# Two-layer modulated transformer with attention, convolution branches and feed-forward network

A Trainium2 kernel in raw Bass, and a series of changes to it. Each change is traced through the code, then its result is given.

The kernel keeps the transposed activations in `X` and runs two layers: modulated normalisation, attention with rotary tables, a convolution branch and a short convolution, gated branches, a mixing product and a feed-forward network. TensorE forms each large product from high and rest parts of its operands and leaves it in one of the two `G` slots, while `M` and `O` hold small transposes, statistics and attention outputs. ScalarE loads modulation weights, takes squares, exponentials and the high parts; VectorE takes rests, maxima, scalings and convolution taps; GpSimd makes the weights' rest parts; the sync queue brings in weight units. Every engine runs its own program, and counted semaphores order them: `s_tile` and `s_free` for the `G` slots, `s_pt`, `s_ph` and `s_pl` for the transposed probabilities in `M`, and `s_adt` for modulation tiles.

## The inputs

The reference program's inputs, by name, type and shape:

~~~text
x: float32 [1, 512, 1024]
c: float32 [1, 1024]
ctx: float32 [1, 256, 1024]
c_ctx: float32 [1024]
w_ada: float32 [2, 1024, 6144]
b_ada: float32 [2, 6144]
w_in: float32 [2, 1024, 6400]
q_norm: float32 [2, 64]
k_norm: float32 [2, 64]
w_attn_o: float32 [2, 512, 1024]
conf_dw_w: float32 [2, 31, 512]
conf_dw_b: float32 [2, 512]
conf_ln_g: float32 [2, 512]
conf_ln_b: float32 [2, 512]
w_conf_out: float32 [2, 512, 1024]
sc_dw_w: float32 [2, 3, 512]
w_sc_out: float32 [2, 512, 1024]
w_mix_out: float32 [2, 1024, 1024]
w_ffn_in: float32 [2, 1024, 5632]
w_ffn_out: float32 [2, 2816, 1024]
~~~

## The kernel

This version passes the check below. Parts that the changes do not touch are left out, as marked.

~~~python
import numpy as np
import concourse.bass as bass
from concourse import mybir
F32, F32R = mybir.dt.float32, mybir.dt.float32r
ALU, ACT, AX = mybir.AluOpType, mybir.ActivationFunctionType, mybir.AxisListType
DEPTH, D, S, LC = 2, 1024, 512, 256
T = S + LC
KD = D // 128
HD, NH, NKV = 64, 8, 2
ATT, KVW = NH * HD, NKV * HD
CW = D // 2
KC = CW // 128
TAPS, SC_TAPS = 31, 3
PAD = TAPS // 2
FFN = 2816
OFF_K, OFF_V, OFF_CONF = ATT, ATT + KVW, ATT + 2 * KVW
OFF_SC = OFF_CONF + 2 * CW
OFF_GATE = OFF_SC + 3 * CW
IN_WIDTH = OFF_GATE + 3 * D
N_MOD = 6
EPS = 1e-6
ROPE_THETA, GRID_W = 10000.0, 64
MT = N_MOD * KD
PARTS = [6, 6, 6, 4]
SEGS = [[(0, S, 0), (S, LC, 1)], [(0, S, 0)]]
WIDTH = [T, S]
GAP = 2 * PAD
CONV_W = [T + GAP, S]
R_CB = 0
R_LG = R_CB + DEPTH * KC
R_LB = R_LG + DEPTH * KC
R_SC = R_LB + DEPTH * KC
R_QN = R_SC + DEPTH * SC_TAPS * KC
R_KN = R_QN + DEPTH
R_C = R_KN + DEPTH
PAR_ROWS = R_C + 2 * KD
CONV_ROWS = TAPS * KC
LOOPS = True
def ctok(c):
    return c if c < S else c + GAP
class Plan:
    def __init__(self):
        self.unit, self.tile, self.last = {}, {}, []
        u = t = 0
        self.tile["load"] = 0
        t += KD
        for l in range(DEPTH):
            phases = [("qkv", [1] * 6), ("conf", [1] * 8), ("att", None)]
            phases += [(("branch", 0), [1, 1, 2] * 4), ("sc", [1] * 12)]
# ... lines 50 to 53 left out
            for name, tiles in phases:
                self.unit[l, name], self.tile[l, name] = u, t
                if name == "att":
                    t += len(steps(l))
                    continue
                for n in tiles:
                    t += n
                    u += 1
                    self.last.append(t)
            assert u % 2 == 0 and t % 2 == 0
        self.tile["store"] = t
        self.units = u
# ... lines 66 to 70 left out
def steps(l):
    return [(g, i, q0 + 128 * j, k0, nk, c0 + 2 * j + g)
            for i, q0, nq, k0, nk, c0 in batches(l) for g in range(NKV) for j in range(nq // 128)]
ADA_FIRST = 2 * KD
ADA_PHASES = [("branch", 0), "sc", ("branch", 2), ("branch", 1), "mix", ("up", 0), ("up", 1)]
ADA_UNITS = [12, 12, 12, 12, KD, 2 * PARTS[0], 2 * PARTS[1]]
ADA_BASE = {ph: sum(ADA_UNITS[:i]) for i, ph in enumerate(ADA_PHASES)}
assert sum(ADA_UNITS) == DEPTH * MT - ADA_FIRST
def loop(eng, n, body):
    if LOOPS and n > 2:
        with eng.Fori(0, n) as i:
            body(i)
# ... lines 83 to 85 left out
def build(nc, A, out):
# ... lines 87 to 89 left out
    def region(name, size):
        at[name] = base + sum(sizes.values())
        sizes[name] = size
    sizes = {}
    region("X", KD * T * 4)
    region("H", KD * T * 8)
    region("AS", KC * T * 8)
    region("CF", KC * T * 8)
    region("DD", KD * T * 4)
    region("EE", 19200)
    region("RAW", 2 * 4096)
    region("WHL", 2 * 8192)
    region("GS", 2 * T * 4)
    region("CONST", 14400)
    def sb(name, shape, dt, where, off=0):
        return nc.alloc_sbuf_tensor_at(name, shape, dt, offset=at[where] + off)
    X = sb("x_T", [128, KD, T], F32, "X")
    H = sb("h_parts", [128, 2, KD, T], F32R, "H")
    ada = sb("ada_weights", [128, ADA_FIRST // 2, KD, 256], F32, "H")
    Q = sb("q_parts", [128, 2, KC, T], F32R, "AS")
    SCO = sb("shortconv_parts", [128, 2, KC, T], F32R, "AS")
    hpad = sb("conf_padded", [128, KC, T + 2 * GAP], F32, "CF")
    CF = sb("conf_parts", [128, 2, KC, T], F32R, "CF")
    ln_sum = sb("ln_sum", [128, T + GAP], F32, "CF")
    ln_sq = sb("ln_square", [128, 2, T + GAP], F32, "CF", 3200)
    sig = sb("ln_sigmoid", [128, 2, T + GAP], F32, "CF", 9600)
    merged = sb("merged", [128, KD, T], F32, "DD")
    xin = sb("x_rows", [128, T // 128, D], F32, "DD")
    qraw = sb("q_raw", [128, 4, T], F32, "DD")
    qsq = sb("q_square", [128, T], F32, "DD", 16 * T)
    qspread = sb("q_inverse_spread", [128, T // 128, 2, HD], F32, "DD", 20 * T)
    qrot = sb("q_rotated", [128, S], F32, "DD", 24 * T)
    rope = sb("rope_tables", [128, 2, S], F32, "DD", 24 * T + 4 * S)
    heads_raw = sb("heads_unscaled", [128, KC, T], F32, "AS", 4 * KC * T)
    PT = sb("probs_T_parts", [128, 2, 2, T // 128, 256], F32R, "DD")
    U = sb("hidden_parts", [128, 2 * PARTS[0], 2, T], F32R, "AS")
    K = sb("k_parts", [128, 2, T], F32R, "EE")
    V = sb("v_parts", [128, 2, T // 128, 128], F32R, "EE", 8 * T)
    P = sb("probs", [128, 2, T], F32, "EE", 16 * T)
# ... lines 129 to 133 left out
    SQ = sb("x_square", [128, 2, T], F32, "EE")
    SSQ = sb("sum_square", [128, T], F32, "EE", 8 * T)
    HT = sb("h_scaled", [128, 2, T], F32, "EE", 12 * T)
# ... lines 137 to 139 left out
    WHL = sb("w_parts", [128, 2, 2, 1024], F32R, "WHL")
    GS = sb("gates", [128, 2, T], F32, "GS")
    pspread = sb("prob_scale_spread", [128, 8, HD], F32, "GS")
    used = [0]
    def const(name, shape):
        t_ = sb(name, shape, F32, "CONST", used[0])
        used[0] += -(-4 * int(np.prod(shape[1:])) // 32) * 32
        return t_
    ident = const("identity", [128, 128])
    swap = const("rope_swap", [128, 128])
    ones = const("ones", [128, 1])
    heads = const("head_columns", [128, 2])
    eps = const("eps", [128, 1])
    bada = const("modulation_bias", [128, DEPTH, MT])
    par = const("parameters", [128, PAR_ROWS])
    cw = const("conv_taps", [128, DEPTH, CONV_ROWS])
    qg = const("head_gains", [128, DEPTH, 2])
    csil = const("silu_c", [128, KD, 2])
    sgc = const("sigmoid_c", [128, 2, KD])
    mods = const("modulation", [128, DEPTH, MT, 2])
    adaw = const("ada_tile_weights", [128, KD, 128])
    sd = const("deviation", [128, 2, 12])
    rs = const("inverse_deviation", [128, 2, 12])
    nmax = const("minus_max", [128, 4])
    psums = const("prob_sums", [128, 48])
    pinv = const("prob_scales", [128, 48])
    assert used[0] <= sizes["CONST"] and at["CONST"] + used[0] <= nc.sbuf_usable_end
    G = nc.alloc_psum_tensor("tiles", [128, 2, 1024], F32)
    M = nc.alloc_psum_tensor("small_wide", [128, 1024], F32)
    O = nc.alloc_psum_tensor("small_pair", [128, 2, 512], F32)
    sem = nc.alloc_semaphore
    s_const, s_in, s_par, s_rope = sem("constants_in"), sem("rows_in"), sem("parameter_rows_in"), sem("rope_in")
    s_ada = [sem(f"ada_in_{i}") for i in range(ADA_FIRST // 2)]
    s_w = [sem(f"raw_in_{i}") for i in range(2)]
    s_out = sem("out_stored")
    s_set = sem("constants_set")
    s_part, s_parc, s_qg = sem("parameters_transposed"), sem("parameters_copied"), sem("gains_scaled")
    s_sgc, s_csil = sem("sigmoid_c_done"), sem("silu_c_done")
    s_adw, s_mt = sem("ada_tile_in"), sem("modulation_tile_done")
    s_adt, s_mod = sem("ada_tile_done"), sem("modulation_steps")
    s_hi, s_lo = sem("w_high_done"), sem("w_rest_done")
    s_tile = sem("tile_done")
    s_free = [sem(f"tile_read_out_{i}") for i in range(2)]
    s_sq, s_ssq = sem("square_done"), sem("square_summed")
    s_stat, s_sd, s_rc, s_inv, s_spread = (sem("statistic_done"), sem("deviation_done"), sem("reciprocal_done"),
                                           sem("inverse_done"), sem("spread_done"))
    s_ht, s_hh, s_h = sem("h_scaled_done"), sem("h_high_done"), sem("h_parts_done")
    s_qsq, s_qn, s_rot, s_qr = sem("q_square_done"), sem("q_scaled"), sem("q_rotation_done"), sem("q_rope_steps")
    s_qh, s_q, s_vh = sem("q_high_done"), sem("q_parts_done"), sem("v_high_done")
    s_nm = sem("minus_max_done")
    s_pt = [sem(f"probs_transposed_{i}") for i in range(2)]
    s_ph = [sem(f"probs_T_high_done_{i}") for i in range(2)]
    s_pl = [sem(f"probs_T_parts_done_{i}") for i in range(2)]
    s_o, s_oc = sem("heads_done"), sem("heads_copied")
    s_pr, s_pi, s_ps = sem("prob_reciprocal_done"), sem("prob_scale_done"), sem("prob_scale_spread_done")
# ... lines 195 to 202 left out
    def f(ap):
        return ap.bitcast(F32)
    def read_out(eng, t, slot):
        eng.wait_ge(s_free[slot], t - slot + 2)
    def ada_tile(n):
        m = n + ADA_FIRST
        return (0, m) if isinstance(n, int) and m < MT else (1, m - MT)
    def ada_number(l, phase, q):
        return ADA_BASE[phase] + q if l == 0 and phase in ADA_BASE else None
    def phase_read_out(eng, t):
        for r in range(2):
            eng.wait_ge(s_free[r], t)
    def lagging(p, lag):
        n = 0 if p - lag == 0 else p - lag - 1
        return n if p - lag == 0 or 1 <= n <= 4 else None
# ... lines 218 to 225 left out
    with nc.Block() as block:
        @block.sync
        def _(sp):
# ... lines 229 to 232 left out
            def rows(block, r, ap):
                dma(stage[r:r + ap.shape[0], block, 0:ap.shape[1]], ap).then_inc(s_par, 16)
            rows(1, R_C, A["c"][0].rearrange("(r p) -> r p", p=128))
            rows(1, R_C + KD, A["c_ctx"].rearrange("(r p) -> r p", p=128))
# ... lines 237 to 239 left out
            for half in range(2):
                for r, name in ((R_QN, "q_norm"), (R_KN, "k_norm")):
                    dma(stage[r:r + DEPTH, 1, 64 * half:64 * half + 64], A[name]).then_inc(s_par, 16)
            rows(0, 0, A["b_ada"].rearrange("l (r p) -> (l r) p", p=128))
            for l in range(DEPTH):
# ... lines 245 to 268 left out
                def conf(i):
                    unit(u + 2 * i, 0, cols(0, wi, 128 * i + OFF_CONF + CW))
                    unit(u + 2 * i + 1, 1, cols(1, wi, 128 * i + OFF_CONF))
# ... lines 272 to 299 left out
                def mix(i):
                    for r in range(2):
                        unit(u_m + 2 * i + r, r, cols(r, wm, 256 * i + 128 * r))
# ... lines 303 to 307 left out
                    def up(i, u_u=u_u, f0=f0):
                        for r in range(2):
                            unit(u_u + 2 * i + r, r, cols(r, wf, 128 * i + 128 * f0 + r * FFN))
                    loop(sp, n, up)
                    wd = A["w_ffn_out"][l][128 * f0:128 * (f0 + n), :].rearrange("(k p) n -> p k n", p=128)
                    def down(i, u_d=u_d, wd=wd):
                        for r in range(2):
                            unit(u_d + 2 * i + r, r, cols(r, wd, 256 * i + 128 * r))
# ... lines 316 to 322 left out
        def _(pe):
            def mm(o_, a, b, start=True, stop=True):
                return nc.tensor.matmul(o_, a, b, start=start, stop=stop)
            def done(ins):
                ins.then_inc(s_tile, 1)
            def take_slot(t, slot):
                if not (isinstance(t, int) and t < 2):
                    pe.wait_ge(s_free[slot], t - slot)
            def three(dst, a, b, first, last):
                mm(dst, a(0), b(0), first, False)
                mm(dst, a(0), b(1), False, False)
                return mm(dst, a(1), b(0), False, last)
            def product(slot, wslot, ks, rhs, width, before_k=None, cut=0, wn=128):
                segs = [(0, 512)] + ([(512, width)] if width > 512 else [])
                for k in range(ks):
                    if before_k:
                        before_k(k)
                    for pw, px in ((0, 0), (0, 1), (1, 0)):
                        w = WHL[:, wslot, pw, k * wn + cut:k * wn + cut + 128]
                        for a, b in segs:
                            ins = mm(G[:, slot, a:b], w, rhs(px, k, a, b),
                                     k == 0 and (pw, px) == (0, 0), k == ks - 1 and pw == 1)
                return ins
            def from_h(part, k, a, b):
                return H[:, part, k, a:b]
            pe.wait_ge(s_const, 48)
            pe.wait_ge(s_par, 16 * (11 + DEPTH))
            nc.tensor.transpose(O[:, 0, 0:DEPTH * MT], stage[0:DEPTH * MT, 0, :], ident[0:DEPTH * MT, 0:DEPTH * MT])
            nc.tensor.transpose(O[:, 0, 128:128 + PAR_ROWS], stage[0:PAR_ROWS, 1, :], ident[0:PAR_ROWS, 0:PAR_ROWS])\
                .then_inc(s_part, 1)
            for l in range(DEPTH):
                ins = nc.tensor.transpose(O[:, 1, 128 * l:128 * l + CONV_ROWS],
                                          stage[0:CONV_ROWS, 2 + l, :], ident[0:CONV_ROWS, 0:CONV_ROWS])
            ins.then_inc(s_part, 1)
            pe.wait_ge(s_in, 32)
            for i in range(KD):
                take_slot(i, i % 2)
                for t in range(T // 128):
                    ins = nc.tensor.transpose(G[:, i % 2, 128 * t:128 * t + 128],
                                              xin[:, t, 128 * i:128 * i + 128], ident[:, :])
                done(ins)
            stats, spreads, squared, normed = [0], [0], [0], [0]
            def statistic(src, width, rhs, n=1, off=lambda c: c):
                k = stats[0]
                if k:
                    pe.wait_ge(s_sd, k)
                for t in range(width // 128):
                    c = off(128 * t)
                    b = 16 * (k % 2) + n * t
                    ins = mm(O[:, 0, b:b + n], src[:, c:c + 128], rhs)
                ins.then_inc(s_stat, 1)
                stats[0] += 1
            def spread(width, n=1):
                k = spreads[0]
                pe.wait_ge(s_inv, k + 1)
                for t in range(width // 128):
                    if n == 1:
                        ins = mm(M[:, 128 * t:128 * t + 128], rs[:, k % 2, t:t + 1].to_broadcast([128, 128]), ident[:, :])
                    else:
                        ins = nc.tensor.transpose(M[:, 128 * t:128 * t + 128],
# ... lines 383 to 385 left out
            def modulation(n):
                if n is None:
                    return
                pe.wait_ge(s_adw, 16 * n + 16)
                pe.wait_ge(*((s_mod, 2) if isinstance(n, int) and n == 0 else (s_mt, n)))
                for k in range(KD):
                    ins = mm(O[:, 1, 0:2], adaw[:, k, :], csil[:, k, :], k == 0, k == KD - 1)
                ins.then_inc(s_adt, 1)
            def norm(width):
                squared[0] += KD - 1
                pe.wait_ge(s_ssq, squared[0])
                statistic(SSQ, width, ones[:, :])
                spread(width)
            def h_ready(k):
                pe.wait_ge(s_h, normed[0] + k + 1)
            pe.wait_ge(s_set, 2)
            for l in range(DEPTH):
                W = WIDTH[l]
                norm(T)
                if l == 0:
                    pe.wait_ge(s_csil, 1)
                    for m in range(ADA_FIRST):
                        j = m // 2
                        if m % 2 == 0:
                            pe.wait_ge(s_ada[j], 16)
                        for k in range(KD):
                            ins = mm(O[:, 1, 2 * m:2 * m + 2], ada[:, j, k, 128 * (m % 2):128 * (m % 2) + 128],
                                     csil[:, k, :], k == 0, k == KD - 1)
                        ins.then_inc(s_adt, 1)
                def qk_steps(p):
                    n = lagging(p, 1)
                    if n is not None:
                        pe.wait_ge(s_qsq, 5 * l + n + 1)
                        statistic(qsq, T if n == 0 else W, heads[:, :], n=2)
                    n = lagging(p, 2)
                    if n is not None:
                        if n == 0:
                            pe.wait_ge(s_h, normed[0])
                        else:
                            pe.wait_ge(s_qn, 5 * l + n)
                        spread(T if n == 0 else W, n=2)
                    n = lagging(p, 3)
                    if n is not None:
                        pe.wait_ge(s_qn, 5 * l + n + 1)
                        if n:
                            pe.wait_ge(s_qr, 3 * (5 * l + n))
                        mm(O[:, 1, 0:S], swap[:, :], qraw[:, n % 4, 0:S]).then_inc(s_rot, 1)
                u, t = plan.unit[l, "qkv"], plan.tile[l, "qkv"]
                for i in range(6):
# ... lines 435 to 459 left out
                def scores(i):
                    g, tile, q0, k0, nk, c = st_[i]
                    r = slice(64 * g, 64 * g + 64)
                    take_slot(t + i, i % 2)
                    for a, b in ([(0, 512), (512, 768)] if nk == T else [(512, 768)]):
                        ins = three(G[:, i % 2, a:b], lambda part: Q[r, part, tile, q0:q0 + 128],
                                    lambda part: K[r, part, a:b], True, True)
                    done(ins)
                def turn(i):
                    g, tile, q0, k0, nk, c = st_[i]
                    read_out(pe, t + i, i % 2)
                    for half, kts in ((0, range(4)), (1, range(4, T // 128))):
                        if k0 > 128 * kts[0]:
                            continue
                        if half == 0:
                            pe.wait_ge(s_pl[0], S // 128 * NH * l + i)
                            if spread_[0]:
                                pe.wait_ge(s_os, spread_[0])
                        else:
                            pe.wait_ge(s_pl[1], s0 + i)
                        for kt in kts:
                            cols_ = slice(128 * kt, 128 * kt + 128)
                            ins = nc.tensor.transpose(M[:, cols_], P[:, i % 2, cols_], ident[:, :])
                        ins.then_inc(s_pt[half], 1)
                def values(j):
                    g, tile, q0, k0, nk, c = st_[2 * j]
                    pe.wait_ge(s_pl[1], s0 + 2 * j + 2)
                    if s0 // 2 + j >= 2:
                        pe.wait_ge(s_oc, s0 // 2 + j - 1)
                    kts = range(k0 // 128, (k0 + nk) // 128)
                    for kt in kts:
                        ins = three(O[:, j % 2, 0:256], lambda part: V[:, part, kt, :],
                                    lambda part: PT[:, j % 2, part, kt, :], kt == kts[0], kt == kts[-1])
                    ins.then_inc(s_o, 1)
                def spread_scales(n):
                    pe.wait_ge(s_pi, b0 + n + 1)
                    pe.wait_ge(s_pl[0], S // 128 * NH * l + min(ends[n] + 3, S // 128 * NH))
                    if b0 + n:
                        pe.wait_ge(s_os, b0 + n)
                    for j in range(bt[n][2] // 128):
                        ins = nc.tensor.transpose(M[:, 128 * j:128 * j + 128],
                                                  pspread[:, 2 * j:2 * j + 2].rearrange("p h d -> p (h d)"), ident[:, :])
                    ins.then_inc(s_ps, 1)
                    spread_[0] = b0 + n + 1
                spread_ = [0]
                pe.wait_ge(s_q, 5 * (l + 1))
                read_out(pe, plan.tile[l, "qkv"] + 1, 1)
                scores(0)
                for i in range(len(st_) + 4):
                    if i + 1 < len(st_):
                        scores(i + 1)
                    if i % 2 == 1 and 3 <= i <= len(st_) + 1:
                        values((i - 3) // 2)
                    if i - 3 in ends:
                        spread_scales(ends.index(i - 3))
                    if i < len(st_):
                        turn(i)
                pe.wait_ge(s_oc, (s0 + len(st_)) // 2)
                def branch(b, i):
                    u, t = plan.unit[l, ("branch", b)] + 3 * i, plan.tile[l, ("branch", b)] + 4 * i
                    Y = (Q, CF, SCO)[b]
                    for n in range(2):
                        pe.wait_ge(s_lo, u + n + 1)
                        take_slot(t + n, n)
                        done(product(n, (i + n) % 2, KD, from_h, W))
                        modulation(ada_number(l, ("branch", b), 3 * i + n))
                    pe.wait_ge(s_lo, u + 3)
                    if i == 0:
                        pe.wait_ge(*((s_ol, b0 + len(bt)), (s_ll, KC * (l + 1)), (s_scl, KC * (l + 1)))[b])
                    for n in range(2):
                        take_slot(t + 2 + n, n)
# ... lines 531 to 585 left out
        def _(pool):
# ... lines 587 to 592 left out
            def rests(phase, n):
                u = plan.unit[l, phase] + 2
                def turn(i):
                    for r in range(2):
                        rest(u + 2 * i + r, r)
                loop(pool, n, turn)
            for r in range(2):
                rest(r, r)
            for l in range(DEPTH):
                W = WIDTH[l]
# ... lines 603 to 631 left out
        def _(act):
            def high(u, slot):
                act.wait_ge(s_w[slot], 16 * (u - slot) + 32)
                nc.scalar.activation(WHL[:, slot, 0, :], raw[:, slot, :], ACT.Copy).then_inc(s_hi, 1)
            def tile_and_high(t, u, slot):
                act.wait_ge(s_tile, t + 1)
                high(u + 2, slot)
            def free(ins, slot):
                ins.then_inc(s_free[slot], 2)
            stats, squares, hh = [0], [0], [0]
            def deviation(n, func, scale):
                k = stats[0]
                act.wait_ge(s_stat, k + 1)
                if k >= 2:
                    act.wait_ge(s_inv, k - 1)
                src = O[:, 0, 16 * (k % 2):16 * (k % 2) + n]
                if func == ACT.Sqrt:
                    ins = nc.scalar.activation(sd[:, k % 2, 0:n], src, func, bias=eps[:, :], scale=scale)
                else:
                    ins = nc.scalar.activation(sd[:, k % 2, 0:n], src, func, scale=scale)
                ins.then_inc(s_sd, 1)
                stats[0] += 1
            def square(i, r, t, width):
                read_out(act, t, r)
                if isinstance(i, int) and i < 3:
                    if i == 0:
                        nc.scalar.activation(SSQ[:, 0:width], X[:, 0, 0:width], ACT.Square).then_inc(s_sq, 1)
                        return
                else:
                    act.wait_ge(s_ssq, squares[0] + i - 2)
                src = X[:, bass.ds(i, 1), 0:width].rearrange("p a n -> p (a n)")
                nc.scalar.activation(SQ[:, r, 0:width], src, ACT.Square).then_inc(s_sq, 1)
            def h_high(shift, segs):
                for i in range(KD):
                    act.wait_ge(s_ht, hh[0] + i + 1)
                    for a, n, v in segs:
                        ins = nc.scalar.activation(H[:, 0, i, a:a + n], HT[:, i % 2, a:a + n], ACT.Identity,
                                                   bias=mods[:, l, shift * KD + i, v:v + 1])
                    ins.then_inc(s_hh, 1)
                hh[0] += KD
            def ada_load(n):
                la, m = ada_tile(n)
                src = A["w_ada"][la].rearrange("(k p) n -> p k n", p=128)[:, :, bass.ds(m * 128, 128)]
                act.dma_start(adaw[:, :, :], src).then_inc(s_adw, 16)
            def modulation(n, more=True):
                if n is None:
                    return
                act.wait_ge(s_adt, ADA_FIRST + 1 + n)
                la, m = ada_tile(n)
                dst = mods[:, la, bass.ds(m, 1), :].rearrange("p a v -> p (a v)")
                nc.scalar.activation(dst, O[:, 1, 0:2], ACT.Identity, bias=bada[:, la, bass.ds(m, 1)]).then_inc(s_mt, 1)
                if more:
                    ada_load(n + 1)
            act.dma_start(xin[:, 0:4, :], A["x"][0].rearrange("(t p) n -> p t n", p=128)).then_inc(s_in, 16)
            act.dma_start(xin[:, 4:6, :], A["ctx"][0].rearrange("(t p) n -> p t n", p=128)).then_inc(s_in, 16)
            w0 = A["w_ada"][0].rearrange("(k p) n -> p k n", p=128)
            act.wait_ge(s_par, 16 * (11 + DEPTH))
            for j in range(ADA_FIRST // 2):
                act.dma_start(ada[:, j], w0[:, :, 256 * j:256 * j + 256]).then_inc(s_ada[j], 16)
            act.wait_ge(s_parc, 1)
            nc.scalar.activation(sgc[:, :, :], par[:, R_C:R_C + 2 * KD].rearrange("p (v k) -> p v k", v=2),
                                 ACT.Sigmoid).then_inc(s_sgc, 1)
            ada_load(0)
            act.wait_ge(s_set, 2)
            for i in range(KD):
                square(i, i % 2, i, T)
            squares[0] += KD - 1
            deviation(T // 128, ACT.Sqrt, 1.0 / D)
            for r in range(2):
                high(r, r)
            for l in range(DEPTH):
                W, segs = WIDTH[l], SEGS[l]
                if l:
                    deviation(T // 128, ACT.Sqrt, 1.0 / D)
                act.wait_ge(*((s_mt, DEPTH * MT - ADA_FIRST) if l else (s_mod, 2)))
                h_high(0, SEGS[0])
                def qk_steps(p):
                    n = lagging(p, 1)
                    if n is not None:
                        deviation(2 * (T if n == 0 else W) // 128, ACT.Sqrt, 1.0 / HD)
                    n = lagging(p, 4)
                    if n is not None:
                        w = T if n == 0 else W
                        act.wait_ge(s_qr, 3 * (5 * l + n + 1))
                        dst = K[:, 0, 0:w] if n == 0 else Q[:, 0, n - 1, 0:w]
                        nc.scalar.activation(dst, qraw[:, n % 4, 0:w], ACT.Copy).then_inc(s_qh, 1)
# ... lines 718 to 744 left out
                def probs(i):
                    g, tile, q0, k0, nk, c = st_[i]
                    act.wait_ge(s_nm, s0 + i + 1)
                    if i >= 2:
                        act.wait_ge(s_pt[1], s0 + i - 1)
                    free(nc.scalar.activation(P[:, i % 2, k0:k0 + nk], G[:, i % 2, k0:k0 + nk], ACT.Exp,
                                              bias=nmax[:, i % 4:i % 4 + 1], accum_out=psums[:, c:c + 1]), i % 2)
                def turned(i):
                    g, tile, q0, k0, nk, c = st_[i]
                    j = i // 2
                    if j >= 2:
                        act.wait_ge(s_o, s0 // 2 + j - 1)
                    for half, (a, b) in enumerate(((0, 4), (4, T // 128))):
                        if k0 > 128 * a:
                            continue
                        act.wait_ge(s_pt[half], (s0 if half else S // 128 * NH * l) + i + 1)
                        nc.scalar.activation(PT[:, j % 2, 0, a:b, 128 * (i % 2):128 * (i % 2) + 128],
                                             M[:, 128 * a:128 * b].rearrange("p (k n) -> p k n", n=128), ACT.Copy)\
                            .then_inc(s_ph[half], 1)
                def outs(j):
                    g, tile, q0, k0, nk, c = st_[2 * j]
                    r = slice(64 * g, 64 * g + 64)
                    act.wait_ge(s_o, s0 // 2 + j + 1)
                    nc.scalar.activation(heads_raw[r, tile, q0:q0 + 256], O[r, j % 2, 0:256], ACT.Copy).then_inc(s_oc, 1)
                def batch_high(n):
                    i, q0, nq = bt[n][:3]
                    act.wait_ge(s_os, b0 + n + 1)
                    nc.scalar.activation(Q[:, 0, i, q0:q0 + nq], heads_raw[:, i, q0:q0 + nq], ACT.Copy).then_inc(s_oh, 1)
                probs(0)
                for i in range(len(st_) + 5):
                    if i + 1 < len(st_):
                        probs(i + 1)
                    if i % 2 == 0 and 4 <= i <= len(st_) + 2:
                        outs(i // 2 - 2)
                    if i - 4 in ends:
                        batch_high(ends.index(i - 4))
                    if i < len(st_):
                        turned(i)
                def branch(b, i, middle=None):
                    u, t = plan.unit[l, ("branch", b)] + 3 * i, plan.tile[l, ("branch", b)] + 4 * i
                    for n in range(2):
                        tile_and_high(t + n, u + n, (i + n) % 2)
                        if i:
                            read_out(act, t - 2 + n, n)
                        free(nc.scalar.activation(GS[:, n, 0:W], G[:, n, 0:W], ACT.Sigmoid), n)
                        modulation(ada_number(l, ("branch", b), 3 * i + n))
                    tile_and_high(t + 3, u + 2, i % 2)
# ... lines 792 to 823 left out
                for n in range(KC):
# ... lines 825 to 827 left out
                    nc.scalar.activation(sig[:, n % 2, 0:Wc], acc[:, n, 0:Wc], ACT.Sigmoid,
                                         bias=par[:, R_LB + KC * l + n:R_LB + KC * l + n + 1]).then_inc(s_lsg, 1)
                act.wait_ge(s_lv, KC * (l + 1))
                for n in range(KC):
# ... lines 832 to 842 left out
                    def turn(i, more=True):
                        for r in range(2):
                            if more:
                                tile_and_high(t + 2 * i + r, u + 2 * i + r, r)
                            if with_squares:
                                square(2 * i + r, r, t + 2 * i + r, width)
                            modulation(ada_number(l, phase, 2 * i + r))
# ... lines 850 to 880 left out
        def _(dve):
            V_ = nc.vector
            def stt(o_, a, s, b, op0, op1):
                return V_.scalar_tensor_tensor(o_, a, s, b, op0, op1)
            def free(ins, slot):
                ins.then_inc(s_free[slot], 2)
            dve.wait_ge(s_part, 1)
            V_.tensor_copy(bada[:, :, :].rearrange("p l m -> p (l m)"), O[:, 0, 0:DEPTH * MT])
            V_.tensor_copy(par[:, :], O[:, 0, 128:128 + PAR_ROWS]).then_inc(s_parc, 1)
            dve.wait_ge(s_part, 2)
            V_.tensor_copy(cw[:, :, :], O[:, 1, 0:128 * DEPTH].rearrange("p (l c) -> p l c", c=128)[:, :, 0:CONV_ROWS])\
                .then_inc(s_parc, 1)
            dve.wait_ge(s_parc, 2)
            for c in (1, 4):
                V_.tensor_scalar(bada[:, :, c * KD:(c + 1) * KD], bada[:, :, c * KD:(c + 1) * KD], 1.0, None, ALU.add)\
                    .then_inc(s_parc, 1)
            for l in range(DEPTH):
                V_.tensor_scalar(qg[:, l, 1:2], par[:, R_QN + l:R_QN + l + 1], HD ** -0.5, None, ALU.mult)
                V_.tensor_copy(qg[:, l, 0:1], par[:, R_KN + l:R_KN + l + 1]).then_inc(s_qg, 1)
            dve.wait_ge(s_sgc, 1)
            V_.tensor_tensor(csil[:, :, :].rearrange("p k v -> p v k"),
                             par[:, R_C:R_C + 2 * KD].rearrange("p (v k) -> p v k", v=2), sgc[:, :, :], ALU.mult)\
                .then_inc(s_csil, 1)
            for i in range(KD):
                dve.wait_ge(s_tile, i + 1)
# ... lines 906 to 932 left out
            def norm(scale, shift, segs, width):
                dve.wait_ge(s_spread, invs[0])
                def scaled(i):
                    if i >= 2:
                        dve.wait_ge(s_h, split[0] + i - 1)
                    for a, n, v in segs:
                        ins = stt(HT[:, i % 2, a:a + n], X[:, i, a:a + n], mods[:, l, scale * KD + i, v:v + 1],
                                  M[:, a:a + n], ALU.mult, ALU.mult)
                    ins.then_inc(s_ht, 1)
                def rests(i):
                    dve.wait_ge(s_hh, norms[0] + i + 1)
                    for a, n, v in segs:
                        ins = stt(H[:, 1, i, a:a + n], HT[:, i % 2, a:a + n], mods[:, l, shift * KD + i, v:v + 1],
                                  f(H[:, 0, i, a:a + n]), ALU.add, ALU.subtract)
                    ins.then_inc(s_h, 1)
                scaled(0)
                for i in range(KD):
                    if i + 1 < KD:
                        scaled(i + 1)
                    rests(i)
                norms[0] += KD
                split[0] += KD
# ... lines 955 to 957 left out
                def turn(i):
                    for r in range(2):
                        dve.wait_ge(s_tile, t + 2 * i + r + 1)
                        for a, n, v in segs:
                            x = X[:, bass.ds(2 * i + r, 1), a:a + n].rearrange("p a n -> p (a n)")
                            m = mods[:, l, bass.ds(2 * i + r + gate * KD, 1), v:v + 1].rearrange("p a n -> p (a n)")
                            ins = stt(x, G[:, r, a:a + n], m, x, ALU.mult, ALU.add)
                        free(ins, r)
                        if with_squares:
                            add_square(2 * i + r, r, WIDTH[l])
# ... lines 968 to 974 left out
            for l in range(DEPTH):
                W, segs, Wc = WIDTH[l], SEGS[l], CONV_W[l]
                inverse(T // 128)
                if l == 0:
                    dve.wait_ge(s_adt, ADA_FIRST)
                    dve.wait_ge(s_parc, 4)
                    for v in range(2):
                        src = O[:, 1, 0:2 * ADA_FIRST].rearrange("p (m v) -> p m v", v=2)[:, :, v]
# ... lines 983 to 985 left out
                else:
                    dve.wait_ge(s_mt, DEPTH * MT - ADA_FIRST)
                norm(1, 0, SEGS[0], T)
                dve.wait_ge(s_rope, 32 * (l + 1))
                dve.wait_ge(s_qg, DEPTH)
                def qk_steps(p):
                    n = lagging(p, 4)
                    if n is not None:
                        w = T if n == 0 else W
                        dve.wait_ge(s_qh, 5 * l + n + 1)
                        hi, lo = [K[:, part, 0:w] if n == 0 else Q[:, part, n - 1, 0:w] for part in range(2)]
                        V_.tensor_tensor(lo, qraw[:, n % 4, 0:w], f(hi), ALU.subtract).then_inc(s_q, 1)
                    n = lagging(p, 1)
                    if n is not None:
                        inverse(2 * (T if n == 0 else W) // 128, "heads")
                    n = lagging(p, 2)
                    if n is not None:
                        w = T if n == 0 else W
                        dve.wait_ge(s_spread, invs[0] - (lagging(p, 1) is not None))
                        tq = plan.tile[l, "qkv"] + (n + 1 if n else 0)
                        read_out(dve, tq, tq % 2)
                        stt(qraw[:, n % 4, 0:w], qraw[:, n % 4, 0:w], qg[:, l, (0 if n == 0 else 1):(1 if n == 0 else 2)],
                            M[:, 0:w], ALU.mult, ALU.mult).then_inc(s_qn, 1)
                    n = lagging(p, 3)
                    if n is not None:
                        q, c = qraw[:, n % 4, 0:S], 3 * (5 * l + n)
                        dve.wait_ge(s_rot, 5 * l + n + 1)
                        if c:
                            dve.wait_ge(s_qr, c)
                        V_.tensor_tensor(qrot[:, :], O[:, 1, 0:S], rope[:, 1, :], ALU.mult).then_inc(s_qr, 1)
                        V_.tensor_tensor(q, q, rope[:, 0, :], ALU.mult).then_inc(s_qr, 1)
                        dve.wait_ge(s_qr, c + 2)
                        V_.tensor_tensor(q, q, qrot[:, :], ALU.add).then_inc(s_qr, 1)
# ... lines 1019 to 1039 left out
                def maxima(i):
                    g, tile, q0, k0, nk, c = st_[i]
                    dve.wait_ge(s_tile, t + i + 1)
                    V_.tensor_reduce(nmax[:, i % 4:i % 4 + 1], G[:, i % 2, k0:k0 + nk], AX.X, ALU.max, negate=True)\
                        .then_inc(s_nm, 1)
                def turned(i):
                    g, tile, q0, k0, nk, col = st_[i]
                    j, c = i // 2, 128 * (i % 2)
                    for half, (a, b) in enumerate(((0, 4), (4, T // 128))):
                        if k0 > 128 * a:
                            continue
                        dve.wait_ge(s_ph[half], (s0 if half else S // 128 * NH * l) + i + 1)
                        V_.tensor_tensor(PT[:, j % 2, 1, a:b, c:c + 128],
                                         M[:, 128 * a:128 * b].rearrange("p (k n) -> p k n", n=128),
                                         f(PT[:, j % 2, 0, a:b, c:c + 128]), ALU.subtract).then_inc(s_pl[half], 1)
                def batch_scales(n):
                    c0, w = bt[n][5], NKV * bt[n][2] // 128
                    phase_read_out(dve, t + ends[n])
                    V_.reciprocal(pinv[:, c0:c0 + w], psums[:, c0:c0 + w]).then_inc(s_pr, 1)
                    dve.wait_ge(s_pr, b0 + n + 1)
                    if b0 + n:
                        dve.wait_ge(s_ps, b0 + n)
                    V_.tensor_copy(pspread[:, 0:w], pinv[:, c0:c0 + w].unsqueeze(2).to_broadcast([128, w, HD]))\
                        .then_inc(s_pi, 1)
                def batch_scaled(n):
                    i, q0, nq = bt[n][:3]
                    dve.wait_ge(s_ps, b0 + n + 1)
                    dve.wait_ge(s_oc, (s0 + ends[n]) // 2)
                    V_.tensor_tensor(heads_raw[:, i, q0:q0 + nq], heads_raw[:, i, q0:q0 + nq], M[:, 0:nq], ALU.mult)\
                        .then_inc(s_os, 1)
                def batch_rest(n):
                    i, q0, nq = bt[n][:3]
                    dve.wait_ge(s_oh, b0 + n + 1)
                    V_.tensor_tensor(Q[:, 1, i, q0:q0 + nq], heads_raw[:, i, q0:q0 + nq], f(Q[:, 0, i, q0:q0 + nq]),
                                     ALU.subtract).then_inc(s_ol, 1)
                maxima(0)
                for i in range(len(st_) + 6):
                    if i + 1 < len(st_):
                        maxima(i + 1)
                    for lag, what in ((0, batch_scales), (3, batch_scaled), (5, batch_rest)):
                        if i - lag in ends:
                            what(ends.index(i - lag))
                    if i < len(st_):
                        turned(i)
                def taps(j0, n):
                    def tap(i):
                        for k in range(KC):
                            step = KC * TAPS * l + KC * j0 + k + KC * i
                            dve.wait_ge(s_tap, step - KC + 1)
                            w = cw[:, l, bass.ds(i * KC + KC * j0 + k, 1)]
                            stt(acc[:, k, 0:Wc], hpad[:, k, bass.ds(i + j0, Wc)], w, acc[:, k, 0:Wc],
                                ALU.mult, ALU.add).then_inc(s_tap, 1)
                    loop(dve, n, tap)
                for k in range(KC):
                    V_.tensor_scalar(acc[:, k, 0:Wc], hpad[:, k, 0:Wc], cw[:, l, k:k + 1],
                                     par[:, R_CB + KC * l + k:R_CB + KC * l + k + 1], ALU.mult, ALU.add).then_inc(s_tap, 1)
                def branch(b, i):
                    t = plan.tile[l, ("branch", b)] + 4 * i
# ... lines 1098 to 1147 left out
                def ln_add(k, out_, in_, src):
                    V_.tensor_tensor(out_, in_, src, ALU.add).then_inc(s_ls, 1)
# ... lines 1150 to 1216 left out
_INS = ['x', 'c', 'ctx', 'c_ctx', 'w_ada', 'b_ada', 'w_in', 'q_norm', 'k_norm', 'w_attn_o', 'conf_dw_w', 'conf_dw_b',
        'conf_ln_g', 'conf_ln_b', 'w_conf_out', 'sc_dw_w', 'w_sc_out', 'w_mix_out', 'w_ffn_in', 'w_ffn_out']
def _constants():
# ... lines 1220 to 1222 left out
    angles = np.concatenate([np.tile((tok // GRID_W).astype(f32)[:, None] * freqs, 2),
                             np.tile((tok % GRID_W).astype(f32)[:, None] * freqs, 2)], axis=1)
    ang = np.tile(angles, 2).T
# ... lines 1226 to 1235 left out
def kernel(**inputs):
# ... lines 1237 to 1240 left out
    for name, a in [(n, np.ascontiguousarray(inputs[n])) for n in _INS] + list(_constants().items()):
        arrays[f"in_{name}"] = a
        aps[name] = nc.dram_tensor(f"in_{name}", a.shape, mybir.dt.from_np(a.dtype), kind="ExternalInput").ap()
    out = nc.dram_tensor("out", (1, S, D), F32, kind="ExternalOutput").ap()
# ... lines 1245 to 1247 left out
~~~

## The check

Each version is built for the chip and then run in the instruction-level simulator with its race detector on. The run must end, and the outputs must be finite and agree with the reference within bounds. A version can fail by a data race (a PSUM bank conflict among them), a semaphore race, a deadlock, NaN or inf, wrong values, a read of memory that it has not written, or a refusal by the build. The simulator fills memory that was never written with NaN and refuses most reads of bytes that still belong to an earlier tile.

## Change 1, to the kernel above

~~~diff
--- before.py
+++ after.py
@@ -105,7 +105,7 @@
         return nc.alloc_sbuf_tensor_at(name, shape, dt, offset=at[where] + off)
     X = sb("x_T", [128, KD, T], F32, "X")
     H = sb("h_parts", [128, 2, KD, T], F32R, "H")
-    ada = sb("ada_weights", [128, ADA_FIRST // 2, KD, 256], F32, "H")
+    ada = sb("ada_weights", [128, 6, KD, 256], F32, "H")
     Q = sb("q_parts", [128, 2, KC, T], F32R, "AS")
     SCO = sb("shortconv_parts", [128, 2, KC, T], F32R, "AS")
     hpad = sb("conf_padded", [128, KC, T + 2 * GAP], F32, "CF")
@@ -169,7 +169,7 @@
     O = nc.alloc_psum_tensor("small_pair", [128, 2, 512], F32)
     sem = nc.alloc_semaphore
     s_const, s_in, s_par, s_rope = sem("constants_in"), sem("rows_in"), sem("parameter_rows_in"), sem("rope_in")
-    s_ada = [sem(f"ada_in_{i}") for i in range(ADA_FIRST // 2)]
+    s_ada = [sem(f"ada_in_{i}") for i in range(6)]
     s_w = [sem(f"raw_in_{i}") for i in range(2)]
     s_out = sem("out_stored")
     s_set = sem("constants_set")
@@ -354,6 +354,15 @@
                 ins = nc.tensor.transpose(O[:, 1, 128 * l:128 * l + CONV_ROWS],
                                           stage[0:CONV_ROWS, 2 + l, :], ident[0:CONV_ROWS, 0:CONV_ROWS])
             ins.then_inc(s_part, 1)
+            pe.wait_ge(s_csil, 1)
+            for m in range(ADA_FIRST):
+                j = m // 2
+                if m % 2 == 0:
+                    pe.wait_ge(s_ada[j % 6], 16 * (j // 6 + 1))
+                for k in range(KD):
+                    ins = mm(O[:, 1, 2 * m:2 * m + 2], ada[:, j % 6, k, 128 * (m % 2):128 * (m % 2) + 128],
+                             csil[:, k, :], k == 0, k == KD - 1)
+                ins.then_inc(s_adt, 1)
             pe.wait_ge(s_in, 32)
             for i in range(KD):
                 take_slot(i, i % 2)
@@ -402,16 +411,6 @@
             for l in range(DEPTH):
                 W = WIDTH[l]
                 norm(T)
-                if l == 0:
-                    pe.wait_ge(s_csil, 1)
-                    for m in range(ADA_FIRST):
-                        j = m // 2
-                        if m % 2 == 0:
-                            pe.wait_ge(s_ada[j], 16)
-                        for k in range(KD):
-                            ins = mm(O[:, 1, 2 * m:2 * m + 2], ada[:, j, k, 128 * (m % 2):128 * (m % 2) + 128],
-                                     csil[:, k, :], k == 0, k == KD - 1)
-                        ins.then_inc(s_adt, 1)
                 def qk_steps(p):
                     n = lagging(p, 1)
                     if n is not None:
@@ -493,7 +492,7 @@
                     ins.then_inc(s_o, 1)
                 def spread_scales(n):
                     pe.wait_ge(s_pi, b0 + n + 1)
-                    pe.wait_ge(s_pl[0], S // 128 * NH * l + min(ends[n] + 3, S // 128 * NH))
+                    pe.wait_ge(s_pl[0], S // 128 * NH * l + min(ends[n] + 2, S // 128 * NH))
                     if b0 + n:
                         pe.wait_ge(s_os, b0 + n)
                     for j in range(bt[n][2] // 128):
@@ -505,13 +504,13 @@
                 pe.wait_ge(s_q, 5 * (l + 1))
                 read_out(pe, plan.tile[l, "qkv"] + 1, 1)
                 scores(0)
-                for i in range(len(st_) + 4):
+                for i in range(len(st_) + 3):
                     if i + 1 < len(st_):
                         scores(i + 1)
-                    if i % 2 == 1 and 3 <= i <= len(st_) + 1:
-                        values((i - 3) // 2)
-                    if i - 3 in ends:
-                        spread_scales(ends.index(i - 3))
+                    if i % 2 == 0 and 2 <= i <= len(st_):
+                        values(i // 2 - 1)
+                    if i - 2 in ends:
+                        spread_scales(ends.index(i - 2))
                     if i < len(st_):
                         turn(i)
                 pe.wait_ge(s_oc, (s0 + len(st_)) // 2)
@@ -685,24 +684,24 @@
             act.dma_start(xin[:, 0:4, :], A["x"][0].rearrange("(t p) n -> p t n", p=128)).then_inc(s_in, 16)
             act.dma_start(xin[:, 4:6, :], A["ctx"][0].rearrange("(t p) n -> p t n", p=128)).then_inc(s_in, 16)
             w0 = A["w_ada"][0].rearrange("(k p) n -> p k n", p=128)
-            act.wait_ge(s_par, 16 * (11 + DEPTH))
             for j in range(ADA_FIRST // 2):
-                act.dma_start(ada[:, j], w0[:, :, 256 * j:256 * j + 256]).then_inc(s_ada[j], 16)
-            act.wait_ge(s_parc, 1)
-            nc.scalar.activation(sgc[:, :, :], par[:, R_C:R_C + 2 * KD].rearrange("p (v k) -> p v k", v=2),
-                                 ACT.Sigmoid).then_inc(s_sgc, 1)
+                if j == 6:
+                    act.wait_ge(s_parc, 1)
+                    nc.scalar.activation(sgc[:, :, :], par[:, R_C:R_C + 2 * KD].rearrange("p (v k) -> p v k", v=2),
+                                         ACT.Sigmoid).then_inc(s_sgc, 1)
+                if j >= 6:
+                    act.wait_ge(s_adt, 2 * (j - 5))
+                act.dma_start(ada[:, j % 6], w0[:, :, 256 * j:256 * j + 256]).then_inc(s_ada[j % 6], 16)
             ada_load(0)
+            for r in range(2):
+                high(r, r)
             act.wait_ge(s_set, 2)
             for i in range(KD):
                 square(i, i % 2, i, T)
             squares[0] += KD - 1
-            deviation(T // 128, ACT.Sqrt, 1.0 / D)
-            for r in range(2):
-                high(r, r)
             for l in range(DEPTH):
                 W, segs = WIDTH[l], SEGS[l]
-                if l:
-                    deviation(T // 128, ACT.Sqrt, 1.0 / D)
+                deviation(T // 128, ACT.Sqrt, 1.0 / D)
                 act.wait_ge(*((s_mt, DEPTH * MT - ADA_FIRST) if l else (s_mod, 2)))
                 h_high(0, SEGS[0])
                 def qk_steps(p):
@@ -774,8 +773,8 @@
                 for i in range(len(st_) + 5):
                     if i + 1 < len(st_):
                         probs(i + 1)
-                    if i % 2 == 0 and 4 <= i <= len(st_) + 2:
-                        outs(i // 2 - 2)
+                    if i % 2 == 0 and 2 <= i <= len(st_):
+                        outs(i // 2 - 1)
                     if i - 4 in ends:
                         batch_high(ends.index(i - 4))
                     if i < len(st_):
@@ -1076,7 +1075,7 @@
                 for i in range(len(st_) + 6):
                     if i + 1 < len(st_):
                         maxima(i + 1)
-                    for lag, what in ((0, batch_scales), (3, batch_scaled), (5, batch_rest)):
+                    for lag, what in ((0, batch_scales), (2, batch_scaled), (5, batch_rest)):
                         if i - lag in ends:
                             what(ends.index(i - lag))
                     if i < len(st_):
~~~

The change loads `ada` through six reused slots, runs its matmuls before the x transposes, reorders ScalarE's start, and shortens several attention lags. Two things are to be checked: whether each `ada` slot is refilled only after `s_adt` counts both its tiles, and whether the `s_pl[0]` count in `spread_scales` covers only turns TensorE has already issued, while protecting `M`.

Load `j` feeds tiles 2j and 2j + 1, and each tile's eighth matmul carries `ins.then_inc(s_adt, 1)`. Load 6 refills slot 0 after `act.wait_ge(s_adt, 2 * (j - 5))`, a count of 2: tiles 0 and 1. Load 7 refills slot 1 after 4: tiles 2 and 3. The Trainium skill's page "TensorE: Matmul & The Clock Gate" states that matmuls complete in program order, so each count covers all reads of its slot. TensorE takes these loads at 32 on `s_ada[0]` and `s_ada[1]`. The sigmoid that leads to `s_csil` precedes the wait, so no circle forms, and VectorE raises `s_csil` after it has copied `cw` out of the `O[:, 1]` columns that these matmuls overwrite.

`spread_scales(n)` runs at step ends[n] + 2, ahead of any `turn(i)` of that step, with ends[n] + 2 turns issued, or all of them for the last batch. Its wait asks for that number, capped at 32, on top of 32 for an earlier layer. VectorE raises `s_pl[0]` on the subtraction reading `M`, itself behind ScalarE's copy through `s_ph[0]`, so both readers of every issued half-0 turn are finished. `pspread` holds 8 entries, two per transpose, so the writes stay within columns 0:512. The next half-0 `turn` waits on `s_os`. `batch_scaled` follows `turned(ends[n] + 1)`, and `values(j)` at step 2j + 2 follows the 2j + 2 turns that its `s_pl[1]` wait counts, so these counts are reachable.

Verdict: it passes the check.

Result: the version passed the check.

## Change 2, to the kernel above

~~~diff
--- before.py
+++ after.py
@@ -505,13 +505,13 @@
                 pe.wait_ge(s_q, 5 * (l + 1))
                 read_out(pe, plan.tile[l, "qkv"] + 1, 1)
                 scores(0)
-                for i in range(len(st_) + 4):
+                for i in range(len(st_) + 3):
                     if i + 1 < len(st_):
                         scores(i + 1)
-                    if i % 2 == 1 and 3 <= i <= len(st_) + 1:
-                        values((i - 3) // 2)
-                    if i - 3 in ends:
-                        spread_scales(ends.index(i - 3))
+                    if i % 2 == 0 and 2 <= i <= len(st_):
+                        values(i // 2 - 1)
+                    if i - 2 in ends:
+                        spread_scales(ends.index(i - 2))
                     if i < len(st_):
                         turn(i)
                 pe.wait_ge(s_oc, (s0 + len(st_)) // 2)
~~~

The change makes TensorE issue `values` and `spread_scales` one step earlier in the attention loop and ends that loop one step sooner. Two things are to be checked: whether the `s_oc` wait in `values` can be met by the `outs` calls ScalarE reaches by then, and whether the `s_pl[0]` wait in `spread_scales` counts only turns already issued ahead of it.

`values(j)` now runs at step 2j + 2 and, in layer 0, waits from j = 2 on for `s_oc` to reach j - 1, which `outs(j - 2)` supplies. ScalarE calls that at its own step 2j. It needs scores through 2j + 1, turns through 2j - 1 and `values(j - 2)`, all ahead of `values(j)` in TensorE's program. This wait can be met.

`spread_scales(n)` now runs at step ends[n] + 2, ahead of any `turn(i)` of that step, so ends[n] + 2 turns are issued, or all of them for the last batch. Its wait is still `min(ends[n] + 3, S // 128 * NH)`. `pspread` has 8 entries, one per step of a batch, so the first batch has at most eight steps and the cap of 32 does not apply. With eight steps, layer 0 needs 11 and ten turns are issued.

The missing `s_pl[0]` increment is VectorE's in `turned(10)`, which waits for `s_ph[0]` at 11. ScalarE raises that after `s_pt[0]` reaches 11. Only `turn(10)` raises `s_pt[0]` to 11, and it stands behind TensorE's blocked wait. The circle is closed.

Verdict: it deadlocks.

Result: the version deadlocked.

~~~text
DeadlockException: Deadlock detected!
simulate(): machine quiescent with 30 timeline(s) still parked — deadlock:
  core 0 I-10823: parked on SemWait { wait: SyncWait { sync_type: semaphore, id: 125, ant_name: Some("w_high_done"), wait_mode: sem_ge_imm, wait_value: Some(17), wait_reg: None }, receive_overhead_ns: 35 }
  core 0 I-10825: parked on DeviceAcquire { device: Engine { engine: Pool, component: WAIT_STAGE }, role: OTHER, parts: DeviceParts { mask: 65535, mode: 0 } }
  core 0 I-10827: parked on DeviceAcquire { device: Engine { engine: Pool, component: WAIT_STAGE }, role: OTHER, parts: DeviceParts { mask: 65535, mode: 0 } }
  core 0 I-10829: parked on DeviceAcquire { device: Engine { engine: Pool, component: WAIT_STAGE }, role: OTHER, parts: DeviceParts { mask: 65535, mode: 0 } }
[cut]
~~~

## Change 3, to the kernel above

~~~diff
--- before.py
+++ after.py
@@ -685,13 +685,17 @@
             act.dma_start(xin[:, 0:4, :], A["x"][0].rearrange("(t p) n -> p t n", p=128)).then_inc(s_in, 16)
             act.dma_start(xin[:, 4:6, :], A["ctx"][0].rearrange("(t p) n -> p t n", p=128)).then_inc(s_in, 16)
             w0 = A["w_ada"][0].rearrange("(k p) n -> p k n", p=128)
-            act.wait_ge(s_par, 16 * (11 + DEPTH))
             for j in range(ADA_FIRST // 2):
-                act.dma_start(ada[:, j], w0[:, :, 256 * j:256 * j + 256]).then_inc(s_ada[j], 16)
-            act.wait_ge(s_parc, 1)
-            nc.scalar.activation(sgc[:, :, :], par[:, R_C:R_C + 2 * KD].rearrange("p (v k) -> p v k", v=2),
-                                 ACT.Sigmoid).then_inc(s_sgc, 1)
+                if j == 6:
+                    act.wait_ge(s_parc, 1)
+                    nc.scalar.activation(sgc[:, :, :], par[:, R_C:R_C + 2 * KD].rearrange("p (v k) -> p v k", v=2),
+                                         ACT.Sigmoid).then_inc(s_sgc, 1)
+                if j >= 6:
+                    act.wait_ge(s_adt, 2 * (j - 5))
+                act.dma_start(ada[:, j % 6], w0[:, :, 256 * j:256 * j + 256]).then_inc(s_ada[j % 6], 16)
             ada_load(0)
+            for r in range(2):
+                high(r, r)
             act.wait_ge(s_set, 2)
             for i in range(KD):
                 square(i, i % 2, i, T)
~~~

The change makes ScalarE load `ada` through slots `j % 6`, with `s_adt` waits from the seventh load on, moves the sigmoid, and adds `high` calls ahead of the `square` calls. Two things are to be checked: whether TensorE can raise `s_adt` before ScalarE reaches its `square` calls, and whether TensorE's reads of `ada` and waits on `s_ada` name the slots and semaphores the loads use.

At `j == 6` ScalarE runs the sigmoid and then stops at `act.wait_ge(s_adt, 2 * (j - 5))`, a count of 2. The first increments of `s_adt` come from TensorE's tile loop under `if l == 0:`, which follows `norm(T)`. There `squared[0] += KD - 1` gives 7, and `pe.wait_ge(s_ssq, squared[0])` waits for seven entries of `square_summed`. The squares to be summed are written into `SSQ` and `SQ` by ScalarE's `square`, and its eight calls stand after the load loop. So ScalarE waits for tiles 0 and 1, TensorE waits in `norm` for sums of squares, and no square has been issued. `s_adt` stays at 0, and the circle is closed.

The loads write `ada[:, j % 6]` and raise `s_ada[j % 6]`, while TensorE still reads `ada[:, j, k, ...]` after `pe.wait_ge(s_ada[j], 16)`. For j = 6 and 7 those entries of `s_ada` are never raised and those slots are never loaded, which is a second fault. It lies twelve tiles into the loop that TensorE never enters, so the first circle is met first.

Verdict: it deadlocks.

Result: the version deadlocked.

~~~text
DeadlockException: Deadlock detected!
simulate(): machine quiescent with 46 timeline(s) still parked — deadlock:
  core 0 I-10780: parked on SemWait { wait: SyncWait { sync_type: semaphore, id: 125, ant_name: Some("w_high_done"), wait_mode: sem_ge_imm, wait_value: Some(1), wait_reg: None }, receive_overhead_ns: 35 }
  core 0 I-10782: parked on DeviceAcquire { device: Engine { engine: Pool, component: WAIT_STAGE }, role: OTHER, parts: DeviceParts { mask: 65535, mode: 0 } }
  core 0 I-10783: parked on DeviceAcquire { device: Engine { engine: Pool, component: WAIT_STAGE }, role: OTHER, parts: DeviceParts { mask: 65535, mode: 0 } }
  core 0 I-10784: parked on DeviceAcquire { device: Engine { engine: Pool, component: WAIT_STAGE }, role: OTHER, parts: DeviceParts { mask: 65535, mode: 0 } }
[cut]
~~~
